# A change to a kernel

A Trainium2 kernel in raw Bass. Each change is traced through the code before it is run; then its result is given, and at the end why.

## The inputs

From the reference program:

~~~python
D_MODEL = 1024
BATCH = 1
SEQ = 1024
DEPTH = 1
D_MIX = D_MODEL
D_SGU = D_MIX // 2
SGU_GROUPS = 4
SGU_GROUP_DIM = D_SGU // SGU_GROUPS
CHUNK = 128
N_HEADS = 8
HEAD_DIM = (D_MIX - D_SGU) // N_HEADS
N_KV_HEADS = 2
GQA_GROUP = N_HEADS // N_KV_HEADS
ROT_DIM = HEAD_DIM // 4
ROPE_THETA = 500000.0
IDX_HEADS = 8
IDX_DIM = 64
TOPK_MAX = 256
Q_BLOCK = 128
D_FF = 4 * D_MODEL
EPS = 1e-6
COL_SIZES = (D_SGU, D_SGU,
             N_HEADS * HEAD_DIM,
             N_KV_HEADS * HEAD_DIM,
             N_KV_HEADS * HEAD_DIM,
             IDX_HEADS * IDX_DIM,
             IDX_DIM,
             IDX_HEADS)
D_IN = sum(COL_SIZES)
_first_inputs = first_inputs
_narrow_inputs = first_inputs
RWKV_WIDTH = D_MODEL // 2
RWKV_HEAD = 64
RWKV_HEADS = RWKV_WIDTH // RWKV_HEAD
DECAY_LORA = 64
AAA_LORA = 64
GATE_LORA = 128
LNX_EPS = 64e-5
DECAY_SCALE = math.exp(-0.5)
SSM_WIDTH = D_MODEL // 2
SSM_GROUP = 16
SSM_GROUPS = SSM_WIDTH // SSM_GROUP
SSM_STATE = 64
def setup_inputs(seed=0):
    out = dict(first_inputs(seed))
    for name, value in second_inputs(seed + 1).items():
        if name != "x":
            out[name + "_2"] = value
    return out
def setup_inputs(seed=0):
    import zlib
    import numpy as np
    out = dict(_drawn_inputs(seed))
    spreads = {}
    factors = {}
    for name, (base, spread) in spreads.items():
        noise = np.random.default_rng([zlib.crc32(name.encode()), seed]).standard_normal(out[name].shape)
        drawn = base * np.exp(spread * noise) if base else spread * noise
        out[name] = __import__('jax').numpy.asarray(drawn.astype(out[name].dtype))
    for name, factor in factors.items():
        out[name] = (out[name] * factor).astype(out[name].dtype)
    return out
~~~

## The kernel

This version passes the check below. Parts that the changes do not touch are left out, as marked.

~~~python
from contextlib import ExitStack, nullcontext
import numpy as np
import concourse.bass as bass
from concourse import mybir
P = 128
S = 1024
D = 1024
HALF = 512
KT = D // P
NT = S // P
D_SGU = 512
HEADS = 8
# ... lines 13 to 50 left out
CONSTS = [
    ("ident", 128), ("ones", 128), ("head_ones", 128), ("rope_swap", 128), ("t_ge_s", 128),
# ... lines 53 to 61 left out
        self.sem = nc.alloc_semaphore(name) if ctx is None else ctx.enter_context(nc.semaphore(name))
# ... lines 63 to 67 left out
        self.sem, self.of, self.base, self.every = of.sem, of, base, every
    def at(self, count):
        return self.of.n + self.base + self.every * count
class Core:
    def __init__(self, nc, ctx, dram):
# ... lines 73 to 75 left out
        self.psum = ctx.enter_context(nc.psum_tensor("psum", [P, 8, HALF], F32))
# ... lines 77 to 91 left out
        self.sq_ready = self.flag("square_ready")
# ... lines 93 to 100 left out
        self.pool_done = self.flag("pool_done")
# ... lines 102 to 104 left out
    def sbuf(self, ctx, name, shape, dt=F32):
# ... lines 106 to 125 left out
    def stay_busy(self, pe, bank, times):
        for _ in range(times):
            pe.matmul(self.psum[:, bank, 0:P], self.const("ident"), self.const("ident"), start=True, stop=True)
# ... lines 129 to 135 left out
    def const(self, name):
        at, n = CONST_AT[name]
        return self.consts[:, at:at + n]
# ... lines 139 to 145 left out
    def wait(self, n=None):
# ... lines 147 to 151 left out
    sem, value = chain
# ... lines 153 to 169 left out
def rms_norm(nc, K, ctx, src, tiles, out, gain, bias=None, add=None, size=None, eps="eps",
             side=None, store=None):
    size = size or tiles * P
    with ExitStack() as ctx:
        sq = K.sbuf(ctx, "squares", [P, 2, S])
# ... lines 175 to 178 left out
        sq0, used0, root0, scale0, scaled0 = (K.sq_ready.n, K.sq_used.n, K.root_ready.n,
                                              K.scale_ready.n, K.scaled.n)
        with nc.Block(no_gpsimd_drain=True) as block:
# ... lines 182 to 195 left out
            def _(act):
                for p in range(pairs):
                    if p >= 2:
                        act.wait_ge(K.sq_used.sem, used0 + p - 1)
                    act.activation(sq[:, p % 2, :], src[:, 2 * p, :], ACT.Square).then_inc(K.sq_ready.sem, 1)
# ... lines 201 to 211 left out
            def _(pe):
                for p in range(pairs):
                    pe.wait_ge(K.pair_summed.sem, pair0 + p + 1)
                    for h in range(2):
                        mm = pe.matmul(K.psum[:, 4 + h, :], K.const("ones"),
# ... lines 217 to 220 left out
            def _(dve):
                for p in range(pairs):
# ... lines 223 to 227 left out
                    dve.wait_ge(K.sq_ready.sem, sq0 + p + 1)
# ... lines 229 to 244 left out
    K.sq_ready.n += pairs
# ... lines 246 to 277 left out
def opening(nc, K, x, of, cos, sin, room, w_val):
# ... lines 279 to 281 left out
    psum = K.psum
    with ExitStack() as ctx:
# ... lines 284 to 286 left out
        part, row, sq = room[:, 0, :], room[0:1, 1, :], room[:, 2:4, :]
# ... lines 288 to 299 left out
        sq0, sq_used0, root0, dve0, act0, pe0 = (f.n for f in (K.sq_ready, K.sq_used, K.root_ready, K.dve_done,
                                                               K.act_done, K.pe_done))
        _, after = K.turn_of_ring()
# ... lines 303 to 313 left out
        with nc.Block(no_gpsimd_drain=True) as block:
# ... lines 315 to 337 left out
            def _(pe):
# ... lines 339 to 353 left out
                for t in range(KT):
                    pe.wait_ge(K.sq_ready.sem, sq0 + t + 1)
                    for h in range(2):
                        mm = pe.matmul(psum[:, 4 + h, :], K.const("ones"), sq[:, t % 2, h * HALF:(h + 1) * HALF],
# ... lines 358 to 362 left out
                for t in range(KT):
                    mm = pe.matmul(psum[:, 6, t:t + 1], part[:, t * P:(t + 1) * P], K.const("ones")[:, 0:1],
# ... lines 365 to 369 left out
                add_to_row(K.const("ones")[:, 0:1], second, False, True)
                for t in range(KT):
                    if t % 4 == 0:
                        pe.wait_ge(row_kept.sem, row_kept.n + t // 4 + 1)
                    mm = pe.matmul(psum[:, 7, t:t + 1], row[:, t * P:(t + 1) * P], K.const("ones")[0:1, 0:1],
# ... lines 375 to 378 left out
            def _(dve):
# ... lines 380 to 397 left out
                c(dve.tensor_scalar(turns[:, P:2 * P], K.const("rope_swap"), 1.0, None, op0=ALU.mult, op1=ALU.add,
                                    accum_out=other_sign[:]))
                c(dve.tensor_tensor(out=other_sign[:], in0=other_sign[:], in1=K.col("inv_freq"), op=ALU.mult))
                dve.tensor_copy(rows_again.rearrange("p (a i) -> p a i", i=16),
                                K.const("ident")[0:16, 0:16].unsqueeze(1).broadcast_to([16, 8, 16])).then_inc(rows_ready, 1)
# ... lines 403 to 429 left out
            def _(act):
# ... lines 431 to 438 left out
                for t in range(KT):
# ... lines 440 to 442 left out
                    act.activation(sq[:, t % 2, :], x[:, t, :], ACT.Square).then_inc(K.sq_ready.sem, 1)
# ... lines 444 to 458 left out
        for f, many in tuple((f, 16) for f in landed) + ((K.load_done, 16), (K.slab_used, len(by_pe)), (K.sq_ready, KT),
# ... lines 460 to 486 left out
def rotate_and_score(nc, K, x, parts, rot, cos, sin, packed, score, val, w_idx, w_val, bits):
# ... lines 488 to 490 left out
    psum = K.psum
    used0, loaded0 = K.slab_used.n + RING, [f.n for f in K.slab_loaded]
    ahead, after = K.turn_of_ring()
# ... lines 494 to 500 left out
    with ExitStack() as ctx:
# ... lines 502 to 505 left out
        slots = [score[:, 2 * S:3 * S], score[:, 3 * S:4 * S]] + [rot[:, t, :] for t in (5, 7, 8, 9)]
        SLOTS = len(slots)
        partner = rot[:, 6, :]
# ... lines 509 to 527 left out
        def relu(i):
            return rot[:, N + i % BUFFERS, 0:(steps[i][0] + 1) * P]
        def relus_by(i):
            return 2 * last_unit[i // 2] + i % 2 + 1
        with nc.Block(no_gpsimd_drain=True) as block:
# ... lines 533 to 574 left out
            def _(pe):
                def score_unit(u):
# ... lines 577 to 582 left out
                    for j in range(2):
                        b, h = steps[2 * p + j]
                        rows = slice((h % 2) * HD, (h % 2 + 1) * HD)
                        mm = pe.matmul(dots(u, j), rot[rows, QI + h // 2, b * P:(b + 1) * P], rot[rows, KI, lo:lo + w],
# ... lines 587 to 619 left out
            def _(act):
# ... lines 621 to 639 left out
                for t in range(N):
# ... lines 641 to 648 left out
                    act.activation(rot[:, t, :], two(2 * (t % 2)), ACT.Copy).then_inc(K.acc_free.sem, 1)
# ... lines 650 to 652 left out
            def _(pool):
                def pack(t):
# ... lines 655 to 658 left out
                    for h in range(2):
                        pool.dma_start(packed[at + h * TURN:at + (h + 1) * TURN, :], rot[h * HD:h * HD + TURN, t, :]) \
                            .then_inc(rows_packed, 16)
                def unpack(g):
                    pool.wait_ge(rotated, g + 1)
                    for n, t in enumerate(GROUPS[g]):
                        for h in range(2):
                            at = 2 * TURN * n + h * TURN
                            pool.dma_start(rot[h * HD:h * HD + TURN, t, :], packed[at:at + TURN, :]).then_inc(unpacked.sem, 16)
# ... lines 668 to 775 left out
    K.slab_high.n += N
    K.slab_split.n += N
    K.acc_free.n += N
    K.tile_high.n += KT
    for f, many in ((mod_added, LATER), (unpacked, 32 * sum(len(g) for g in GROUPS)), (values_made, NT), (values_copied, NT)):
        f.n += many
    K.tile_split.n += KT
    for t in range(N):
# ... lines 784 to 790 stand in the diff
def select_and_gate(nc, K, parts, merged, score, bits, rot, rot_operand, found, cos, sin, packed, turn_operands):
    high, low = parts
    zu = merged[:, 0:4, :]
    TILES = len(SCORED)
    NARROW, FOLDS = TILES - 1, 3
    UNFOLDED = (0, 1, 2, 3, 4, 6, 8, 9, 10, 11, 15, 16, 19, 21, 22, 23, 24, 25, 26, 27, 28)
    folded = [i for i in range(31) if i not in UNFOLDED]
    LEFT = (SCORED[NARROW] + 1) * P >> (FOLDS - 1)
    ours, theirs = slice(SIGNED, TILES), slice(0, SIGNED)
    slabs = 2 * RING
    ahead, after = K.turn_of_ring()
    assert ahead
    with ExitStack() as ctx:
# ... lines 804 to 812 left out
        below = K.sbuf(ctx, "below_zero", [P, TILES])
        most, side, grow = (K.sbuf(ctx, n, [P, SIGNED]) for n in ("most_less", "side", "to_next"))
        take, sign, test, top = (ints(n, [P, TILES]) for n in ("bit_taken", "sign_bits", "test_bits", "top_bit"))
        step = ints("step_bits", [P, 31, TILES])
        w = K.sbuf(ctx, "w_spatial", [P, 4, P])
        bias = K.sbuf(ctx, "b_spatial", [P, 4, P])
        ms = K.sbuf(ctx, "mean_squares", [P, NT, 4])
        marks = K.sbuf(ctx, "marks", [P, (SCORED[NARROW] + 1) * P])[:]
# ... lines 821 to 828 stand in the diff
        mod_made = K.shared_flag("mod_added")
        (token_ready, token_gelued, gate_gelued, squared, mean_made, power_set, inverted, normed, mask_made,
         mix_ready, mix_biased, test_made, signs_counted, narrow_folded, rows_packed, rotated) = (K.flag(n).sem for n in (
             "token_ready", "token_gelued", "gate_gelued", "gate_squared", "gate_mean",
             "minus_half_set", "gate_inverted", "gate_normed", "gate_mask_made", "mix_ready", "mix_biased", "test_made",
             "signs_counted", "narrow_folded", "last_rot_rows_packed", "last_rows_rotated"))
        part_rounded, part_split, part_used, late_kept = (K.flag(n).sem for n in (
            "part_rounded", "part_split", "part_used", "late_tile_kept"))
# ... lines 837 to 853 left out
        with nc.Block(no_gpsimd_drain=True) as block:
            @block.sync
            def _(sp):
                sp.dma_start(w[:], K.dram["w_spatial"]).then_inc(K.load_done.sem, 16)
                sp.dma_start(bias[:], K.dram["b_spatial"].broadcast_to([P, 4, P])).then_inc(K.load_done.sem, 16)
                def pack(g, n):
                    t = LATE_GROUPS[g][n]
                    for h in range(2):
                        at, of = (2 * n + h) * TURN, h * HD
                        sp.dma_start(packed[at:at + TURN, :], rot[of:of + TURN, t, :]).then_inc(rows_packed, 16)
                        for u in range(2):
                            sp.dma_start(partner[at + 8 * u:at + 8 * u + 8, :], rot[of + 8 - 8 * u:of + 16 - 8 * u, t, :]) \
                                .then_inc(rows_packed, 16)
                def unpack(g):
                    sp.wait_ge(rotated, 3 * g + 3)
                    for n, t in enumerate(LATE_GROUPS[g]):
                        for h in range(2):
                            at = (2 * n + h) * TURN
                            sp.dma_start(rot[h * HD:h * HD + TURN, t, :], packed[at:at + TURN, :]).then_inc(unpacked.sem, 16)
# ... lines 873 to 901 left out
            def _(pe):
# ... lines 903 to 917 left out
                def sum_mod(n, t):
                    return pe.matmul(K.psum[:, 7, n * KT + t:n * KT + t + 1], zu[:, n, t * P:(t + 1) * P],
                                     K.const("ones")[:, 0:1], start=True, stop=True)
# ... lines 921 to 973 left out
                        tokens(n, slot)
                for n in range(len(LATE_TILES)):
                    late_tile(n)
                gate(0)
                gate(1)
                gate(2)
                mix(0)
                mix(1)
# ... lines 982 to 993 stand in the diff
                    act.wait_ge(K.slab_used.sem, used0 + RING + RING + t + 1)
                    act.wait_ge(K.pe_done.sem, pe0 + 1)
                    act.activation(zu[:, t, :], K.psum[:, 2 * t:2 * t + 2, :].rearrange("p b f -> p (b f)"),
                                   ACT.Gelu_apprx_tanh).then_inc(gate_gelued, 1)
                def square(n):
                    act.wait_ge(token_gelued, n + 1)
                    if n:
                        act.wait_ge(squared, n)
                    else:
                        act.wait_ge(K.pe_done.sem, pe0 + 1)
                    for g in range(4):
                        ins = act.activation(scrap[:, g * P:(g + 1) * P], zv[:, n, g * P:(g + 1) * P], ACT.Square,
# ... lines 1006 to 1013 left out
                def keep_late(n):
                    act.wait_ge(part_used, n + 1)
                    bank = LATE_BANKS[n]
                    act.activation(rot[:, LATE_TILES[n], :], K.psum[:, bank:bank + 2, :].rearrange("p b f -> p (b f)"), ACT.Copy) \
# ... lines 1018 to 1048 left out
                for i in range(31):
                    count_signs(i)
                    if i in KEPT:
                        keep_late(KEPT[i])
                    for n in GELUS.get(i, ()):
                        gelu(n)
                    if i in ROUNDED:
                        round_part(ROUNDED[i])
                    if i in SQUARES:
                        square(SQUARES[i])
# ... lines 1059 to 1067 stand in the diff
                    b, before = SCORED[NARROW], FOLDS * folded.index(i)
                    pool.wait_ge(test_made, i + 1)
                    pool.tensor_scalar(marks, score[:, score_at(b):score_at(b + 1)], test[:, NARROW:NARROW + 1].bitcast(F32),
                                       None, op0=ALU.is_ge).then_inc(narrow_folded, 1)
                    for n in range(1, FOLDS):
                        width = (b + 1) * P >> n
                        pool.wait_ge(narrow_folded, before + n)
                        pool.tensor_tensor(out=marks[:, 0:width], in0=marks[:, 0:width], in1=marks[:, width:2 * width],
# ... lines 1076 to 1109 left out
                def gated(m):
                    g, h = m // 2, m % 2
                    pool.wait_ge(mix_biased, m + 1)
                    pool.tensor_tensor(out=zu[:, g, h * HALF:(h + 1) * HALF], in0=mixed[m],
                                       in1=zu[:, g, h * HALF:(h + 1) * HALF], op=ALU.mult).then_inc(K.pool_done.sem, 1)
# ... lines 1115 to 1136 left out
                gated(0)
                gated(1)
                for m in (2, 3, 4, 5):
                    gated(m)
            @block.vector
            def _(dve):
                c = Chain(dve, K.dve_done)
                def add_bias(m):
                    g = m // 2
                    dve.wait_ge(mix_ready, m + 1)
                    if m in (4, 5):
                        dve.wait_ge(K.pool_done.sem, pool0 + m - 3)
                    dve.scalar_tensor_tensor(
# ... lines 1150 to 1152 left out
                        .then_inc(mix_biased, 1)
# ... lines 1154 to 1244 left out
                c(dve.scalar_tensor_tensor(out=grow[:], in0=count[:, theirs], scalar=TOPK - 0.5, in1=grow[:],
                                           op0=ALU.is_ge, op1=ALU.mult))
                c(dve.tensor_tensor(out=found[:, theirs].bitcast(F32), in0=found[:, theirs].bitcast(F32), in1=grow[:],
                                    op=ALU.add))
                for m in range(2, 8):
                    add_bias(m)
                K.dve_done.n = c.n
    K.load_done.n += 32
# ... lines 1253 to 1259 stand in the diff
        f.n += 16 * many
def attend(nc, K, rot, val, never, found, out, gated):
    LOGITS, TURNED, VALUES = 4, 2, 0
    COPIES, SUMS = 4, 4
    order = [1] + SCORED + [0]
    steps = [(b, u) for b in order for u in range(HEADS)]
    pairs = len(steps) // 2
# ... lines 1267 to 1279 left out
    with ExitStack() as ctx:
        logit = rot[:, 0:COPIES, :]
# ... lines 1282 to 1284 left out
        turned = K.sbuf(ctx, "p_turned_sbuf", [P, 2, NT, 2, 4, P])
# ... lines 1286 to 1289 left out
        scrap = K.sbuf(ctx, "square_out", [P, HEADS * HD])
        ms = K.sbuf(ctx, "mean_square", [P, 2])
        power = K.sbuf(ctx, "power", [P, 1])
        away = K.sbuf(ctx, "away", [P, 1])
        (logits_ready, logits_masked, exp_done, p_turned, copied_by_act, copied_by_dve, pv_ready, y_evicted, y_by_token,
         sum_inverted, y_made, y_squared, mean_made, inverted, y_scaled, y_turned, y_stored, power_set, gain_taken) = (K.flag(n).sem for n in (
             "logits_ready", "logits_masked", "exp_done", "p_turned", "p_copied_by_act", "p_copied_by_dve", "pv_ready",
             "y_evicted", "y_by_token", "sum_inverted", "y_made", "y_squared", "y_mean_made", "y_inverted", "y_scaled",
# ... lines 1298 to 1304 stand in the diff
            if n <= HALF:
                return psum[:, bank, 0:n]
            return psum[:, bank:bank + 2, :].rearrange("p b f -> p (b f)")[:, 0:n]
        def wait_copied(eng, n):
            eng.wait_ge(p_copied[copier(n)], copied_by[n])
        def turned_bank(n):
            i, half = banks[n]
            b, u = steps[i]
            k, width = 4 * half, min(4, b + 1 - 4 * half)
            return (turned[:, (i // HEADS) % 2, k:k + width, u % 2, u // 2, :],
# ... lines 1315 to 1336 left out
                eng.wait_ge(pv_ready, i // HEADS - 1)
        with nc.Block(no_gpsimd_drain=True) as block:
            @block.gpsimd
            def _(pool):
                for h in range(2):
                    half = gated[:, 3, h * HALF:(h + 1) * HALF]
                    pool.tensor_tensor(out=half, in0=out[:, 0, h * HALF:(h + 1) * HALF], in1=half, op=ALU.mult) \
                        .then_inc(K.pool_done.sem, 1)
# ... lines 1345 to 1352 stand in the diff
                wait_ties(pool, 1)
                for t in range(4):
                    pool.wait_ge(gain_taken, t + 1)
                    pool.tensor_tensor(out=gated[:, t, :], in0=gated[:, t, :], in1=gated_root, op=ALU.mult) \
                        .then_inc(gated_normed.sem, 1)
                pool.wait_ge(power_set, 1)
                for a in range(NT):
                    m = ms[:, a % 2:a % 2 + 1]
# ... lines 1361 to 1363 left out
            def _(pe):
                def logits(p):
# ... lines 1366 to 1368 left out
                    for lo in range(0, n, HALF):
                        w = min(HALF, n - lo)
                        for i in pair:
# ... lines 1372 to 1375 left out
                            mm = pe.matmul(psum[:, logit_banks(i)[lo // HALF], 0:w],
                                           rot[rows, Q + u // 2, b * P:(b + 1) * P], rot[rows, KK, lo:lo + w],
# ... lines 1378 to 1380 left out
                def turn(i):
                    b = steps[i][0]
                    pe.wait_ge(exp_done, i + 1)
                    for half in range(1 if b < 4 else 2):
# ... lines 1385 to 1387 left out
                        for k in range(4 * half, min(b + 1, 4 * half + 4)):
                            mm = pe.transpose(psum[:, TURNED + n % 2, (k % 4) * P:(k % 4 + 1) * P],
                                              logit[:, i % COPIES, k * P:(k + 1) * P], K.const("ident"))
                        mm.then_inc(p_turned, 1)
                def values(a, part):
# ... lines 1393 to 1399 left out
                    for k in range(part * (b + 1) // 4, (part + 1) * (b + 1) // 4):
                        for g in range(2):
                            mm = pe.matmul(psum[g * HD:(g + 1) * HD, VALUES + a % 2, :], val[:, k, g * HD:(g + 1) * HD],
                                           turned[:, a % 2, k, g].rearrange("p j t -> p (j t)"),
# ... lines 1404 to 1406 left out
                def by_token(a):
                    pe.wait_ge(y_evicted, a + 1)
                    for j in range(4):
                        mm = pe.transpose(psum[:, VALUES + a % 2, j * P:(j + 1) * P], y_t[:, a % 2, j * P:(j + 1) * P],
                                          K.const("ident"))
                    mm.then_inc(y_by_token, 1)
                def turn_y(a):
                    pe.wait_ge(y_scaled, a + 1)
                    flat = y[:, a % 2].rearrange("p h d -> p (h d)")
                    for j in range(4):
# ... lines 1417 to 1434 stand in the diff
                    if p == VALUES_FROM:
                        pe.wait_ge(gated_rooted.sem, gated_rooted.n + 1)
                    if VALUES_FROM <= p <= pairs:
                        values((p - VALUES_FROM) // 4, (p - VALUES_FROM) % 4)
                    if p == pairs + 1:
                        for part in range(4):
# ... lines 1441 to 1448 stand in the diff
                        if a == NT - 2:
                            K.stay_busy(pe, LOGITS + 1, 14)
                        turn_y(a)
                K.stay_busy(pe, LOGITS + 1, 7)
            @block.scalar
            def _(act):
                def exponentials(i):
                    b, u = steps[i]
# ... lines 1457 to 1466 left out
                def mean_square(a):
# ... lines 1468 to 1470 left out
                    act.activation(scrap[:], y[:, a % 2].rearrange("p h d -> p (h d)"), ACT.Square,
                                   accum_out=ms[:, a % 2:a % 2 + 1]).then_inc(y_squared, 1)
                def log_gated():
                    act.wait_ge(gated_summed.sem, gated_summed.n + 1)
                    act.activation(gated_root, psum[:, GATED_SUM:GATED_SUM + 2, :].rearrange("p b f -> p (b f)"), ACT.Ln,
                                   scale=1.0 / D_SGU, bias=K.col("eps")).then_inc(gated_rooted.sem, 1)
                def root_gated():
                    act.wait_ge(gated_rooted.sem, gated_rooted.n + 1)
                    act.activation(gated_root, gated_root, ACT.Exp, scale=-0.5).then_inc(gated_rooted.sem, 1)
# ... lines 1480 to 1489 stand in the diff
                    for n in copies_of(i - 1, 0):
                        to, of = turned_bank(n)
                        wait_turned(act, n)
                        act.activation(to, of, ACT.Copy).then_inc(copied_by_act, 1)
                    for a in due(i, EVICT, HEADS):
                        evict(a)
                    for a in due(i, SQUARE, HEADS):
                        mean_square(a)
            @block.vector
            def _(dve):
# ... lines 1500 to 1516 left out
                    if part == 4:
                        c(dve.scalar_tensor_tensor(out=s, in0=s, scalar=found_j, in1=same, op0=ALU.is_le, op1=ALU.mult))
                        selected.append(c.n)
                        assert c.n == before_ties + tie_steps * (j + 1)
                def mask(i):
                    b, u = steps[i]
                    a, n = i // HEADS, (b + 1) * P
                    if u == 0 and b in SCORED:
                        c.wait(selected[a - 1])
                    dve.wait_ge(logits_ready, i + 1)
                    if i >= COPIES:
                        dve.wait_ge(p_turned, last_bank[i - COPIES] + 1)
                    dve.tensor_tensor_reduce(out=logit[:, i % COPIES, 0:n], in0=keys(logit_banks(i)[0], n),
                                             in1=never[:, score_at(b):score_at(b + 1)], scale=-HD ** -0.5,
                                             scalar=3.0e38, op0=ALU.add, op1=ALU.min,
                                             accum_out=low[:, a % 2, u:u + 1]).then_inc(logits_masked, 1)
                def divide(a):
                    dve.wait_ge(exp_done, HEADS * (a + 1))
                    dve.reciprocal(total[:, a % SUMS, :], total[:, a % SUMS, :]).then_inc(sum_inverted, 1)
                    dve.wait_ge(y_by_token, a + 1)
# ... lines 1537 to 1558 left out
                for i in range(len(steps) + 10):
# ... lines 1560 to 1567 left out
                    if i // HEADS < len(SCORED):
                        select(i // HEADS, i % HEADS)
                    for a in due(i, DIVIDE, HEADS):
                        divide(a)
                    for a in due(i, MEAN, HEADS):
                        mean(a)
                    for a in due(i, SCALE, HEADS):
                        scale(a)
# ... lines 1576 to 1582 stand in the diff
    SLOTS, REC = 6, 7 * HALF
    x_kept, p1_kept_dram, hid_dram, s2_dram = kept
    ahead, after = K.turn_of_ring()
    assert ahead
    halves = (slice(0, HALF), slice(HALF, S))
    (x, x_operand), (room, room_operand), (hid_b, hid_operand) = x_twin, room_twin, hid_twin
    psum = K.psum
    ones = K.const("ones")
# ... lines 1591 to 1634 left out
    with ExitStack() as ctx:
# ... lines 1636 to 1769 left out
        def sum_last_squares(pe, many):
            for t in many:
# ... lines 1772 to 1774 left out
                pe.matmul(psum[:, 4, :], ones, sq_at(begin[X3_0] + t), start=t == 0, stop=t == KT - 1).then_inc(sq_summed.sem, 1)
# ... lines 1776 to 1778 left out
        with nc.Block(no_gpsimd_drain=True) if shared_block is None else nullcontext(shared_block) as block:
# ... lines 1780 to 1943 left out
            def _(pe):
                def sum_of(bank, of, begins=True, ends=True):
                    return pe.matmul(psum[:, bank, :], ones, of, start=begins, stop=ends)
# ... lines 1947 to 2127 left out
            def _(act):
                relus = [0]
                def square(j, of):
                    if taken_first(j) is not None:
                        wait_taken(act, taken_first(j))
                    act.activation(sq_at(j), of, ACT.Square).then_inc(sq_made.sem, 1)
# ... lines 2134 to 2159 left out
                def square_output(i):
# ... lines 2161 to 2170 left out
                    act.activation(tiles(stage, i % 2), of, ACT.Square).then_inc(mix_squared.sem, 1)
                def square_first_x(t):
                    act.wait_ge(added.sem, added0 + t + 1)
                    act.activation(tiles(o, t), residual(0, t), ACT.Square).then_inc(sq_made.sem, 1)
# ... lines 2175 to 2204 left out
                def square_h11(m):
                    at = tiles(stage, 2 + m % 3)
                    wait(act, h11_relu, m + 1)
                    act.activation(at, at, ACT.Square).then_inc(h11_made.sem, 1)
# ... lines 2209 to 2248 left out
                def square_hidden(at, count, signal):
                    wait(act, relu_done, count)
                    act.activation(at, at, ACT.Square).then_inc(signal.sem, 1)
# ... lines 2252 to 2921 left out
def shift_and_features(nc, K, h, parts, parts_dram, decay_dram, gate_dram, mag, s5_dram, w_ahead, block):
# ... lines 2923 to 2926 left out
    psum = K.psum
# ... lines 2928 to 2932 left out
    ahead, after = K.turn_of_ring()
# ... lines 2934 to 2955 left out
    with ExitStack() as ctx:
# ... lines 2957 to 3034 left out
        with nullcontext():
            @block.vector
            def _(dve):
# ... lines 3038 to 3066 left out
                    done(("before", j, g), dve.tensor_tensor(out=tmp[:, g, :], in0=run[:, g, :], in1=rate[:, g, :],
                                                             op=ALU.subtract))
# ... lines 3069 to 3196 left out
                def skip_diagonal():
                    for side in range(2):
                        rows = lag_rows(side, 0)
                        c(dve.tensor_tensor(
                            out=skip_at[rows].rearrange("p (t f) c -> p t f c", f=4),
                            in0=K.const("ident")[rows, rows].unsqueeze(1).unsqueeze(1).broadcast_to([16, 4, 4, 16]),
# ... lines 3203 to 3389 left out
            def _(pe):
# ... lines 3391 to 3437 left out
                def sums_by_quadrant(of):
                    for g in range(2):
                        for odd in range(2):
                            rows = of_heads(odd)
                            mm = pe.matmul(sums_of(g, odd), K.const("head_ones")[rows, rows], of[rows, g, :], start=True, stop=True)
# ... lines 3443 to 3451 left out
                def turn_win(o):
# ... lines 3453 to 3455 left out
                    for s in range(M):
                        mm = pe.transpose(psum[:, 4 + s // 4, (s % 4) * P:(s % 4 + 1) * P],
                                          win[:, o, s].rearrange("p m c -> p (m c)"), K.const("ident"))
# ... lines 3459 to 3499 left out
            def _(act):
# ... lines 3501 to 3532 left out
                def square(j, g):
# ... lines 3534 to 3537 left out
                    done(("square", j, g), act.activation(norm[:, g, :], kk[:, g, :], ACT.Square))
                def exps(j, g):
                    act.wait_ge(dve_sem, dve_at["before", j, g])
# ... lines 3541 to 3619 left out
def rwkv_chunks(nc, K, parts_dram, con, decay, y, bonus, gate, room, more_room, u_tokens, u_dram, block, w_parts):
    H, LEVELS = HEADS, 4
    TURNS = 4
    with ExitStack() as ctx:
# ... lines 3624 to 3627 left out
        (loaded_even, loaded_odd, consts_made, abde_ready, abde_masked, low_ready, low_masked, eye_made, t_started,
         off_made, turned, turned_copied, bv_ready, bv_copied) = signals(
# ... lines 3630 to 3667 left out
        psum = K.psum
# ... lines 3669 to 3696 left out
        with nullcontext():
            @block.sync
            def _(sp):
# ... lines 3700 to 3703 left out
                for n in range(1, NT):
                    if n >= 2:
                        sp.wait_ge(turned, TURNS * (n - 1))
# ... lines 3707 to 3720 left out
            def _(pe):
# ... lines 3722 to 3768 left out
                def turn_alpha(n):
# ... lines 3770 to 3773 left out
                    all_quadrants(lambda k, odd, j: psum[ROWS[odd], 4, (k * WT + j) * CH:(k * WT + j + 1) * CH],
                                  lambda k, odd, j: x[ROWS[odd], ALPHA, j, chunk(1 - k)],
                                  lambda k, odd, j: eye[ROWS[odd], :]).then_inc(turned, 1)
                def turn_v(n):
# ... lines 3778 to 3784 left out
                    mm.then_inc(turned, 1)
                def turn_ends(n):
                    pe.wait_ge(low_masked, n + 1)
                    for c in range(2):
                        for j in range(WT):
                            mm = pe.transpose(psum[:, 6 + c, j * P:(j + 1) * P], pair(n, slice(0, P), BETA_END, j, c),
                                              K.const("ident"))
                        mm.then_inc(turned, 1)
# ... lines 3793 to 3809 left out
                def turn_t(n, lv):
# ... lines 3811 to 3814 left out
                    for j in range(WT):
                        mm = pe.transpose(psum[:, 2, j * P:(j + 1) * P], flat(T[:, n % 2, 2 * j:2 * j + 2, :]),
                                          K.const("ident"))
# ... lines 3818 to 3909 left out
                def variance(n):
                    pe.wait_ge(squared, n + 1)
                    pe.wait_ge(upper_x_made, min(n + 2, NT))
                    pe.matmul(psum[:, 3, :], K.const("head_ones"), sq[:], start=True, stop=True).then_inc(var_ready, 1)
# ... lines 3914 to 3985 left out
            def _(act):
                def copy_alpha(n):
                    act.wait_ge(turned, TURNS * n + 1)
# ... lines 3989 to 3992 left out
                def copy_v(n):
                    act.wait_ge(turned, TURNS * n + 2)
# ... lines 3995 to 3997 left out
                def copy_ends(n):
                    for c in range(2):
                        act.wait_ge(turned, TURNS * n + 3 + c)
# ... lines 4001 to 4030 left out
                def square(n):
# ... lines 4032 to 4034 left out
                    act.activation(sq[:].rearrange("p (j t) -> p j t", j=WT), y[:, :, tokens(n)], ACT.Square) \
# ... lines 4036 to 4085 left out
            def _(dve):
                wait_u2(dve)
                dve.memset(z[:, 0], 0.0).then_inc(z_made, 1)
                dve.scalar_tensor_tensor(out=centre[:], in0=K.const("head_ones"), scalar=-1.0 / HD,
                                         in1=K.const("ident"), op0=ALU.mult, op1=ALU.add).then_inc(centre_made, 1)
# ... lines 4091 to 4235 left out
            def _(pool):
                ident = K.const("ident")
# ... lines 4238 to 4286 left out
    ahead, after = K.turn_of_ring()
# ... lines 4288 to 4365 left out
def ssm_steps(nc, K, s5, u, places):
    mag, table, q, win_t, toeplitz = s5
    u_t, t, run, x = places
    psum = K.psum
# ... lines 4370 to 4382 left out
    def turn_u(pe, four):
# ... lines 4384 to 4387 left out
        else:
            pe.wait_ge(K.dve_done.sem, at["turned", four - 2])
        for g in range(2):
            for i in range(4):
                mm = pe.transpose(psum[:, turn_banks[four] + g, i * P:(i + 1) * P], u[:, 2 * (4 * four + i) + g, :],
                                  K.const("ident"))
# ... lines 4394 to 4412 left out
    def turn_inputs(c, four):
# ... lines 4414 to 4424 left out
        at["turned", four] = c.n
        for o, op in ((0, ALU.add), (1, ALU.subtract)):
            c.wait(at["turned", four] - 2 + 2 * o)
            c.step(dve.tensor_tensor(out=t[:, o], in0=t[:, o], in1=run[:, o], op=op))
    def scan(c, four):
        dve = c.eng
        for o in range(2):
            c.wait(at["turned", four] + 1 + o)
# ... lines 4433 to 4454 left out
def rwkv_output(nc, K, out, y, parts, w_parts, g_a, gate_dram, s5, s5_dram, u_dram, last_tile, ssm, block):
# ... lines 4456 to 4459 left out
    psum = K.psum
    used0, loaded0 = K.slab_used.n + RING, [f.n for f in K.slab_loaded]
    high0, split0, tile0, xhigh0 = K.slab_high.n, K.slab_split.n, K.tile_split.n, K.tile_high.n
    free0, gated0, load0, pool0 = K.acc_free.n + 2, K.posted.n + 2, K.load_done.n, K.pool_done.n
    ahead, after = K.turn_of_ring()
# ... lines 4465 to 4469 left out
    with nullcontext():
# ... lines 4471 to 4491 left out
        with nullcontext():
            @block.sync
            def _(sp):
# ... lines 4495 to 4512 left out
                sp.wait_ge(K.pool_done.sem, pool0 + 1)
# ... lines 4514 to 4524 left out
            def _(pool):
                last_tile["shift_bonus"](NT - 1)
                pool.wait_ge(K.tile_split.sem, tile0 + 2 * WT)
                pool.memset(toeplitz, 0.0).then_inc(K.pool_done.sem, 1)
# ... lines 4529 to 4628 left out
    for f, many in ((K.slab_used, N), (K.slab_high, N), (K.slab_split, N), (K.tile_high, BY_ACT + WT), (K.tile_split, 2 * WT), (late_rounded, WT - BY_ACT),
                    (K.acc_free, N), (K.posted, N), (K.load_done, 16 * LOADS), (K.pool_done, 1), (landed[0], 16),
# ... lines 4631 to 4634 left out
def ssm_blocks(nc, K, s5, ssm, y, block):
    mag, table, q, win_t, toeplitz = s5
    N, B, QUADS = SSM_TILES, BLOCK, SSM_TILES // 4
    psum = K.psum
    with ExitStack() as ctx:
# ... lines 4640 to 4647 left out
        with nullcontext():
# ... lines 4649 to 4658 left out
            def _(pe):
# ... lines 4660 to 4682 left out
                def turn_y(four):
                    pe.wait_ge(out_copied, 2 * four + 2)
                    for half in range(2):
                        if four:
                            pe.wait_ge(y_made, 2 * (four - 1) + half + 1)
                        for i in range(4):
                            of = y_tok[:, four % 2, 4 * half + i].rearrange("p s g c -> p (s g c)")
                            mm = pe.transpose(psum[:, 6 + half, i * P:(i + 1) * P], of, K.const("ident"))
# ... lines 4691 to 4734 left out
def combine(nc, K, ya, yb, ys, gate, gate_operand, gate_dram, last_four, block):
# ... lines 4736 to 4742 left out
    psum = K.psum
    weights = [K.dram["w_glu"][n // 2 + KT * (n % 2)] for n in range(N)]
    ahead, after = K.turn_of_ring()
# ... lines 4746 to 4750 left out
    with ExitStack() as ctx:
# ... lines 4752 to 4755 left out
        gated, mixed, half_ready, half_passed = (K.flag(n).sem for n in (
# ... lines 4757 to 4763 left out
        with nullcontext():
# ... lines 4765 to 4854 left out
            def _(dve):
# ... lines 4856 to 4861 left out
                def gate_value(t):
                    dve.wait_ge(landed[t // 2].sem, landed0[t // 2] + 16)
                    dve.wait_ge(K.acc_free.sem, accfree0 + 2 * t + 1)
                    dve.tensor_tensor(out=yb[:, t, :], in0=yb[:, t, :], in1=gate[:, t, :], op=ALU.mult).then_inc(gated, 1)
                def mix(t, cols, count):
                    dve.wait_ge(gated, t + 1)
# ... lines 4868 to 4898 left out
def build(nc, dram):
    with ExitStack() as ctx:
        K = Core(nc, ctx, dram)
        full, narrow = KT * P, WT * P
        K.ring_order = [
            (dram["w_ada"], full), ([dram["w_rot"][t] for t in ROT_ORDER], full), (dram["w_v"], full),
            (dram["w_out"], full), ([dram["w_shift"][t] for t in SHIFT_ORDER], full), (dram["w_u2"], full),
            (dram["w_rwkv_proj"], narrow), ([dram["w_glu"][n // 2 + KT * (n % 2)] for n in range(2 * KT)], narrow),
            (dram["w_out2"], full),
        ]
        K.passing = []
        x_t = dram["x"].rearrange("(t p) s -> p t s", p=P)
        merged, merged_operand = K.twin(ctx, "merged", [P, KT, S])
        with ExitStack() as proj:
            rot, rot_operand = K.twin(proj, "q_k_qi_ki", [P, 10, S])
# ... lines 4914 to 4918 left out
            with ExitStack() as angles:
                turns = [K.twin(angles, name, [P, S]) for name in ("cos", "sin", "rot_rows")]
                cos, sin, packed = (turn for turn, _ in turns)
                with ExitStack() as inner:
                    parts = K.pair(inner, "h", [P, KT, S])
                    w_val = score[:, 0:KT * 136].rearrange("p (k f) -> p k f", k=KT)
                    opening(nc, K, merged, x_t, cos, sin, rot, w_val)
                    rotate_and_score(nc, K, merged, parts, rot, cos, sin, packed, score, val, w_idx, w_val, bits)
                select_and_gate(nc, K, parts, merged, score, bits, rot, rot_operand, found, cos, sin, packed,
                                [operand for _, operand in turns])
            attend(nc, K, rot, val, score, found, merged[:, 4:8, :], merged[:, 0:4, :])
# ... lines 4930 to 4956 left out
        with ExitStack() as sm:
            y = K.sbuf(sm, "y", [P, WT, S])
            with ExitStack() as rw:
# ... lines 4960 to 4972 left out
                turned, run = (K.sbuf(rw, name, [P, 2, 4, P]) for name in ("turned_inputs", "scanned"))
                states = K.ring[:, :, WT * P:2 * WT * P].rearrange("p (b o) (s f) -> p b o s f", b=2, s=4)
                u_place, u_rows = [u_early], y[:].rearrange("p t (n f) -> p (t n) f", f=P)
                ssm = ssm_steps(nc, K, s5, u_rows, (u_place, turned, run, states))
# ... lines 4977 to 5005 left out
def shape_constants():
# ... lines 5007 to 5012 left out
    put("ones", np.ones((P, P)))
# ... lines 5014 to 5103 left out
    name, shape = _OUT
# ... lines 5105 to 5108 left out
~~~

## The check

Each version is built for the chip and then run in the instruction-level simulator with its race detector on. The run must end, and the outputs must be finite and agree with the reference within bounds. A version can fail by a data race, a semaphore race, a deadlock, NaN or inf, wrong values, a read of memory that it has not written, or a refusal by the build. The simulator fills memory that was never written with NaN and refuses most reads of bytes that still belong to an earlier tile.

## Change 1, to the kernel above

~~~diff
--- before.py
+++ after.py
@@ -784,7 +784,7 @@
         K.slab_loaded[t % RING].n += 16
     for q in range(FIRST_BY_RING, LATER):
         K.slab_loaded[RING_MODS[(q - FIRST_BY_RING) % 2]].n += 16
-GATED_SQUARES, GATED_SUM = (4, 0, 1), 0
+GATED_SUM = 0
 LATE_BANKS = (0, 2, 4)
 PARTS = ("v 0", "v 1", "v 2", "v 3", "tile 7", "tile 8", "tile 9", "u 0", "u 1", "u 2", "u 3")
 PART_ROOMS = (0, 1, 2, 3, 0, 1, 0, 1, 0, 1, 4)
@@ -821,8 +821,6 @@
         partner, partner_operand = K.twin(ctx, "rot_partners", [P, S])
         mixed = [rot[:, 2 + m // 2, m % 2 * HALF:(m % 2 + 1) * HALF] for m in range(4)] * 2
         mixed[6:8] = [merged[:, 4, m * HALF:(m + 1) * HALF] for m in range(2)]
-        gated_squares = [rot[:, o, :] for o in GATED_SQUARES]
-        gated_squared = K.sq_ready
         scrap = zu[:, 3, 0:HALF]
         used0, loaded0, load0 = K.slab_used.n, [f.n for f in K.slab_loaded], K.load_done.n
         pool0, pe0 = K.pool_done.n, K.pe_done.n
@@ -982,12 +980,6 @@
                 gate(3)
                 mix(2)
                 mix(3)
-                pe.wait_ge(mix_biased, 4)
-                for t, squares in enumerate(gated_squares):
-                    pe.wait_ge(gated_squared.sem, gated_squared.n + t + 1)
-                    for h in range(2):
-                        pe.matmul(K.psum[:, GATED_SUM + h, :], K.const("ones"), squares[:, h * HALF:(h + 1) * HALF],
-                                  start=(t == 0), stop=False)
             @block.scalar
             def _(act):
                 def gelu_gate(t):
@@ -1059,9 +1051,6 @@
                     if i in GATES:
                         gelu_gate(GATES[i])
                 gelu_gate(3)
-                for t, squares in enumerate(gated_squares):
-                    act.wait_ge(K.pool_done.sem, pool0 + 2 * t + 2)
-                    act.activation(squares, zu[:, t, :], ACT.Square).then_inc(gated_squared.sem, 1)
             @block.gpsimd
             def _(pool):
                 def fold_narrow(i):
@@ -1253,7 +1242,6 @@
     unpacked.n += 32 * sum(len(tiles) for tiles in LATE_GROUPS)
     K.pool_done.n += 6
     K.pe_done.n += 1
-    K.sq_ready.n += len(GATED_SQUARES)
     mod_made.n += 1
     K.slab_used.n += slabs
     for f, many in zip(K.slab_loaded, slab_loads):
@@ -1298,7 +1286,7 @@
              "y_turned", "y_stored", "power_set", "gated_gain_taken"))
         psum = K.psum
         p_copied = (copied_by_act, copied_by_dve)
-        gated_squares = turned[:, 1].rearrange("p k g j t -> p (k g j t)")[:, 0:S]
+        gated_squares = turned[:, 1].rearrange("p k g j t -> p (k g j t)")[:, 0:4 * S].rearrange("p (t s) -> p t s", t=4)
         gated_root = rot[:, COPIES, :]
         gated_squared, gated_summed, gated_rooted, gated_normed = K.sq_ready, K.sq_used, K.root_ready, K.scaled
         def keys(bank, n):
@@ -1345,8 +1333,7 @@
                 pool.memset(power[:], -0.5).then_inc(power_set, 1)
                 wait_ties(pool, 0)
                 for t in range(4):
-                    if t == 3:
-                        pool.wait_ge(gated_squared.sem, gated_squared.n + 1)
+                    pool.wait_ge(gated_squared.sem, gated_squared.n + t + 1)
                     pool.tensor_scalar(gated[:, t, :], gated[:, t, :], K.col("g_out_sgu", t), None, op0=ALU.mult) \
                         .then_inc(gain_taken, 1)
                 pool.wait_ge(gated_rooted.sem, gated_rooted.n + 2)
@@ -1417,18 +1404,19 @@
                         mm = pe.transpose(psum[:, VALUES + a % 2, j * P:(j + 1) * P], flat[:, j * P:(j + 1) * P],
                                           K.const("ident"))
                     mm.then_inc(y_turned, 1)
-                def sum_gated():
-                    pe.wait_ge(gated_squared.sem, gated_squared.n + 1)
+                def sum_gated(t):
+                    pe.wait_ge(gated_squared.sem, gated_squared.n + t + 1)
                     for h in range(2):
-                        mm = pe.matmul(psum[:, GATED_SUM + h, :], K.const("ones"), gated_squares[:, h * HALF:(h + 1) * HALF],
-                                       start=False, stop=True)
-                    mm.then_inc(gated_summed.sem, 1)
+                        mm = pe.matmul(psum[:, GATED_SUM + h, :], K.const("ones"), gated_squares[:, t, h * HALF:(h + 1) * HALF],
+                                       start=(t == 0), stop=(t == 3))
+                    if t == 3:
+                        mm.then_inc(gated_summed.sem, 1)
                 for name in ("rot_unpacked", "rot_last_unpacked"):
                     pe.wait_ge(K.shared_flag(name).sem, K.shared_flag(name).n)
                 for p in range(pairs + 5):
                     if p < pairs:
                         logits(p)
-                    if p < 4:
+                    if p < 2:
                         K.stay_busy(pe, LOGITS + 1, 3)
                     if 1 <= p <= pairs:
                         turn(2 * p - 2)
@@ -1441,8 +1429,8 @@
                             values(NT - 1, part)
                     if 1 <= p <= pairs:
                         turn(2 * p - 1)
-                    if p == 2:
-                        sum_gated()
+                    if 1 <= p <= 4:
+                        sum_gated(p - 1)
                     for a in due(p, BY_TOKEN, 4):
                         by_token(a)
                     for a in due(p, TURN_Y, 4):
@@ -1480,10 +1468,10 @@
                 for i in range(len(steps) + 8):
                     if i < len(steps):
                         exponentials(i)
-                    if i == 3:
-                        act.wait_ge(K.pool_done.sem, K.pool_done.n + 2)
-                        act.activation(gated_squares, gated[:, 3, :], ACT.Square).then_inc(gated_squared.sem, 1)
-                    if i == 5:
+                    if i < 4:
+                        act.wait_ge(K.pool_done.sem, K.pool_done.n + (2 if i == 3 else 0))
+                        act.activation(gated_squares[:, i, :], gated[:, i, :], ACT.Square).then_inc(gated_squared.sem, 1)
+                    if i == 7:
                         log_gated()
                     if i == 9:
                         root_gated()
@@ -1576,7 +1564,7 @@
                     for a in due(i, STORE, HEADS):
                         store(a)
                 K.dve_done.n = c.n
-        for f, n in ((gated_squared, 1), (gated_summed, 1), (gated_rooted, 2), (gated_normed, 4), (K.pool_done, 2)):
+        for f, n in ((gated_squared, 4), (gated_summed, 1), (gated_rooted, 2), (gated_normed, 4), (K.pool_done, 2)):
             f.n += n
 def mix_and_ffn(nc, K, x_twin, room_twin, hid_twin, weights, x_from, w_up, w_down, gain, bias, first, x_dram, kept, out=None, shared_block=None, begun=None):
     OUTS, MIX, PAIRS, STEPS = 4, 2 * KT, FT // 2, 56
~~~

### Trace

1. Hunks in order.
   - The constant `GATED_SQUARES` goes; `GATED_SUM = 0` stays (PSUM banks 0 and 1).
   - `select_and_gate` loses the views rot[:, 4], rot[:, 0], rot[:, 1] and the alias of `K.sq_ready`.
   - Its PE loses `wait_ge(mix_biased, 4)` and six matmuls into banks 0 and 1.
   - Its ACT loses three squares and the waits `pool0 + 2 * t + 2`, i.e. pool0+2, +4, +6.
   - `K.sq_ready.n` loses its +3.
   - In `attend`, `gated_squares` grows from S to 4*S columns of `turned[:, 1]`, viewed as four tiles.
   - Pool's gain waits for square t+1 at every t.
   - `sum_gated(t)` opens the group at t=0 and closes it at t=3. Calls come at p=1..4, and `stay_busy` falls to p<2.
   - ACT squares at i=0..3, and the log moves from i=5 to i=7.
   - The final bump of `gated_squared` is 4.

2. Does the enlarged view fit? `turned` is [P, 2, 8, 2, 4, 128], so `turned[:, 1]` holds 8*2*4*128 = 8192 floats. The slice takes 4096, which is k=0..3 of parity 1. Tile t is exactly k=t (2*4*128 = 1024 = S). `"p (t s) -> p t s"` with t=4 gives s=1024. No allocation grows, and all operands are fp32 SBUF.

3. Can squares be overwritten by probabilities before PE reads them? `turned_bank` writes parity `(i // HEADS) % 2`, so parity 1 begins at step 8. The copy of step 8 needs its transpose signal from `turn(8)`. `turn(2 * p - 2)` gives turn(8) at p=5, and `sum_gated(3)` is issued at p=4 after turn(7). The Trainium skill's tensor engine page says MATMULs start and complete in program order, so the p_turned increment of turn(8) follows the last read of the squares. The parity-0 copies of steps 0..7 touch other bytes.

4. Semaphore counts for the squares. Before, three came from the earlier block and one from `attend`; now four come from `attend`. The base n is lower by 3 and the closing bump is 4, so the total is unchanged. PE call t waits n+t+1 = n+1..n+4, and ACT increments at i=0..3. Pool waits n+1..n+4 before overwriting `gated[:, t, :]` in place, so each gain follows the square that read that tile.

5. Are the tiles squared at i=0..2 finished? `gated(m)` writes zu[:, m//2] for m=0..5, six increments, and `K.pool_done.n += 6`. ACT waits `K.pool_done.n + 0`, which is all six. At i=3 it waits for two more, and those come from Pool's opening loop on `gated[:, 3, ...]`. One engine posts all eight in order, so neither threshold can be met by the wrong increment.

6. The accumulation group. At p=1, t=0 has start=True in banks 0 and 1. t=1 and t=2 continue, and t=3 stops and signals on the second half. Between p=1 and p=4 PE writes transposes to banks 2 and 3 (TURNED), logits to banks from 4 up, and `stay_busy` to bank 5. None of these clears bits in banks 0 or 1. DVE's `add_bias` reads of the mix banks belong to the preceding Block. `attend`'s Pool already reads out[:, 0], DVE's mixed[6:8], with no wait, so that Block's end does order DVE work.

7. Does `values` enter banks 0 and 1 too early, or deadlock? VALUES_FROM is left out, but its value follows. pairs = 64/2 = 32, p=33 does all four parts of a=7, and p=VALUES_FROM..32 must give the 28 parts of a=0..6. So VALUES_FROM is 5. PE waits there for `gated_rooted.n + 1`, after the p=4 call to sum_gated(3), so the wait does not precede its own producer.

8. The ACT log at i=7. It follows exponentials(7) and waits for gated_summed.
   - PE reaches sum_gated(3) after turn(7), which needs exp_done of 8, given by exponentials(7).
   - turn(7) reuses a bank last used by step 5. If ACT makes copies of step 5, they come at i=6, ahead of the log. DVE's share of the copies is in left-out lines.
   - sum_gated(3) needs the square from i=3, which needs Pool's first two multiplications. Those precede `wait_ties`.
   - Root at i=9 still follows the log, and Pool's wait for n+2 follows both.
   
   No cycle appears.

9. What else did the removed ACT waits order? The third one, pool0+6, held ACT inside the earlier Block until gated(5) finished. The Block is made with `no_gpsimd_drain=True`. gated(4) and gated(5) read mixed[4:6] = rot[:, 2], and gated(2) and gated(3) read rot[:, 3]. In `attend`, `logit = rot[:, 0:COPIES, :]`, and DVE's mask(2) writes rot[:, 2, 0:256] (b=1, n=256). `mask` waits for logits_ready (and p_turned from i=4), not for pool_done. ACT's new wait comes after exponentials(0) and does not hold DVE back from mask(2).

10. Can a Pool read still be in flight then? `add_bias` for m=4, 5 waits only pool0+1 and +2, so DVE can leave with gated(2) to gated(5) pending on Pool. If the Block's end waits for Pool's completion, the order holds. If it waits only for issue, mask(2) is unordered against gated(4). The printed code does not show which. The start of the DVE loop and of `logits(p)`, where a wait could stand, are left out. The layout gives a hint: mixed[6:8], consumed inside `attend`, was moved out of rot, while mixed[4:6] was left there as finished within the earlier Block. The hint does not prove the order.

11. The other removed wait, PE's `mix_biased` 4, guarded only the removed matmuls into banks 0 and 1. rot[:, 4] is now first written by `log_gated` through `gated_root`, before any read under that name. The squares' bytes are written by ACT before PE reads them, so no unwritten data is met.

12. Weighing. Arithmetic, counts, group flags and the PE/ACT order all close. The riskiest new access is squares over k=0..3 of `turned[:, 1]`, closed by turn(8) standing after sum_gated(3). The one open place is the Pool tail against DVE's logits in rot[:, 2] and rot[:, 3], which would be a data race if the Block's end does not cover Pool. No printed line establishes that failure, so a pass is forecast with that reservation.

Verdict before the run: it passes the check (chance of passing: 63 in 100).

### Result

The version failed with a data race.

~~~text
RaceCondition: Single-core race (core 0)
WRITE(q_k_qi_ki) without proper synchronization with prior op READ(q_k_qi_ki) which is Pool instruction #170, but this WRITE is only synchronized with Pool instructions through #167.
Prior Instruction I-2730 :  PL TensorTensor wait:S[mix_biased]>=5 out=[dt.float32@merged_set+2048:[[8192, 128], [1, 512]]] in=[dt.float32@q_k_qi_ki_set+2048:[[10240, 128], [1, 512]], dt.float32@merged_set+2048:[[8192, 128], [1, 512]]] op=AluOpType.mult  update:S[pool_done]++1
Current Instruction I-4737 : DVE TENSOR_TENSOR_REDUCE_ADD_MIN wait:S[logits_ready]>=3 out=[dt.float32@q_k_qi_ki_set+2048:[[10240, 128], [1, 256]], dt.float32@minus_max_set+2:[[16, 128], [1, 1]]] in=[dt.float32@psum_set+2048:[[4096, 128], [1, 256]], dt.float32@score_set+128:[[4608, 128], [1, 256]], 300000000000000000000000000000000000000, -0.125] isa_opcode=174 verify=True op_name=TENSOR_TENSOR_REDUCE_ADD_MIN rd1_en=True subdim=0 shape=CustomDveShape.TTSS imm2=0.0 row=1 perf_max=0 stateful=False 
~~~

## Trying a fix

Step 9 found it: Pool #170, I-2730 with mix_biased>=5, is gated(4) reading rot[:, 2]; I-4737, DVE with logits_ready>=3, is mask(2) writing 256 of those columns. #167 is gated(1), add_bias(5)'s pool0+2. DVE must await gated(4), and gated(2), gated(3) for mask(3).

~~~diff
--- before.py
+++ after.py
@@ -1512,4 +1512,6 @@
                     if u == 0 and b in SCORED:
                         c.wait(selected[a - 1])
+                    if i == 2:
+                        dve.wait_ge(K.pool_done.sem, K.pool_done.n)
                     dve.wait_ge(logits_ready, i + 1)
                     if i >= COPIES:
~~~

K.pool_done.n already includes the six gated increments, so mask(2) and every later mask follow all Pool reads of rot[:, 2] and rot[:, 3]. Pool's two further increments come after the counted ones on one engine. Pool needs only mix_biased values posted before DVE leaves the earlier Block, so no cycle arises. The remaining risk is a fault hidden behind this one, around the enlarged squares or left-out waits. Chance of passing: 85 in 100.

The patched version passed the check.

The run confirms that the wait closes the reported race and that no second fault shows; the patched version was not run on a chip. The patch cures the fault. Against "gated(3) for mask(3)": with n = 256, `mask(3)` touches only `gated(2)`'s half of `rot[:, 3]`; `gated(3)`'s half is written by later, wider masks. Given up is overlap of `mask(2)` with `gated(5)`, which reads the other half of `rot[:, 2]`.

## Why change 1 failed

The rule is in the message and in the Trainium skill's overview: engines are independent, and unsynced access to the same memory is a real hazard. Formerly ACT waited pool0+6 before the third square, and PE waited for that square (`gated_squared.n + t + 1` = n+3) before `logits`, so every `logits_ready` followed all six multiplies. A chip could overwrite the gate's input (not run).

The trace in hindsight. Steps 9 and 10 named the exact pair, and step 12 kept it only as a reservation to a forecast pass. The slip is in steps 1 and 11. Step 11 says "The other removed wait, PE's `mix_biased` 4". PE also lost `pe.wait_ge(gated_squared.sem, gated_squared.n + t + 1)`, the link that carried Pool's completion through ACT to PE and so to `logits_ready`.

Step 9 looked only at what ACT itself was held from. With the PE link listed, the passing kernel needs no join of Pool at the Block's end, so step 10's hint from `mixed[4:6]` staying in `rot` falls away.

Two printed lines already spoke against such a join: `nc.Block(no_gpsimd_drain=True)`, and the change's own wait for `K.pool_done.n + 0` at i=0, which a join would make needless. Step 6's inference concerned DVE, not Pool. Walking PE's p=1 pass, `logits(p)` before `turn(2 * p - 1)` and `sum_gated(p - 1)`, would have shown that the replacement wait comes too late: `logits(1)` already posts what `mask(2)` waits for. The patched version gives DVE its own wait there.

To carry over. When a change removes or moves waits, above all around a block opened with `no_gpsimd_drain=True`, list every removed wait on every engine and follow each chain onward to third engines. Then check that a remaining or new wait, an explicit drain or a Block's end that drains the engine reaches each later access that conflicts with one the old chain ordered: a write to bytes still being read, as here with Pool's, any access to bytes still being written, or in PSUM another engine's access to the same bank and quadrant.
